# A change to a kernel

A Trainium2 kernel in raw Bass. Each change is traced through the code before it is run; then its result is given, and at the end why.

## The inputs

From the reference program:

~~~python
D_MODEL = 1024
BATCH = 1
SEQ = 256
DEPTH = 1
DEC_BATCH = 8
DEC_SEQ = 4
PAST_LEN = 2048
PAGE_SIZE = 128
HEAD_DIM = 64
ROPE_DIM = HEAD_DIM // 4
ROPE_THETA = 500000.0
SWA_Q_HEADS = 8
SWA_KV_HEADS = 2
SWA_WINDOW = 128
DIL_PAIRS = ((128, 1), (512, 4), (2048, 16))
DIL_KV_HEADS = 4
DIL_Q_HEADS = DIL_KV_HEADS * len(DIL_PAIRS)
DIL_MAX_WINDOW = 2048
MEM_TOKENS = 256
MEM_HEADS = 4
N_BRANCHES = 3
N_EXPERTS = 32
TOP_K = 4
D_FF = D_MODEL
SWIGLU_LIMIT = 7.0
SWIGLU_ALPHA = 1.702
BLOCK = 128
MOE_BLOCK = 128
RMS_EPS = 1e-5
IN_SPLITS = (SWA_Q_HEADS * HEAD_DIM, SWA_KV_HEADS * HEAD_DIM, SWA_KV_HEADS * HEAD_DIM,
             DIL_Q_HEADS * HEAD_DIM, DIL_KV_HEADS * HEAD_DIM, DIL_KV_HEADS * HEAD_DIM,
             MEM_HEADS * HEAD_DIM, N_BRANCHES * D_MODEL)
IN_WIDTH = sum(IN_SPLITS)
kernel_name = 'hybrid_swa_dilated_mem_moe_step'
_drawn_inputs = setup_inputs
def setup_inputs(seed: int = 0) -> dict:
    key = jax.random.key(seed)
    ks = jax.random.split(key, 26)
    f32 = jnp.float32
    def nrm(k, shape, scale):
        return jax.random.normal(k, shape, f32) * scale
    def gain(k, shape):
        return 1.0 + 0.05 * jax.random.normal(k, shape, f32)
    d = D_MODEL
    la = min(SWA_WINDOW, PAST_LEN)
    lb = min(DIL_MAX_WINDOW, PAST_LEN)
    kva = (DEPTH, DEC_BATCH, la, SWA_KV_HEADS, HEAD_DIM)
    kvb = (DEPTH, DEC_BATCH, lb, DIL_KV_HEADS, HEAD_DIM)
    kvm = (DEPTH, DEC_BATCH, MEM_TOKENS, MEM_HEADS, HEAD_DIM)
    wa = SWA_Q_HEADS * HEAD_DIM
    wb = DIL_KV_HEADS * HEAD_DIM
    wc = MEM_HEADS * HEAD_DIM
    return {
        'x_prompt': nrm(ks[0], (BATCH, SEQ, d), 1.0),
        'x_sample': nrm(ks[1], (DEC_BATCH, DEC_SEQ, d), 1.0),
        'cache_swa_k': nrm(ks[2], kva, 1.0),
        'cache_swa_v': nrm(ks[3], kva, 1.0),
        'cache_dil_k': nrm(ks[4], kvb, 1.0),
        'cache_dil_v': nrm(ks[5], kvb, 1.0),
        'cache_mem_k': nrm(ks[6], kvm, 1.0),
        'cache_mem_v': nrm(ks[7], kvm, 1.0),
        'mem_prompt': nrm(ks[8], (BATCH, MEM_TOKENS, d), 1.0),
        'norm_attn': gain(ks[9], (DEPTH, d)),
        'norm_mem': gain(ks[10], (DEPTH, d)),
        'w_in': nrm(ks[11], (DEPTH, d, IN_WIDTH), d ** -0.5),
        'w_mem_kv': nrm(ks[12], (DEPTH, d, 2 * wc), d ** -0.5),
        'sinks': nrm(ks[13], (DEPTH, SWA_Q_HEADS), 0.5),
        'w_br_a': nrm(ks[14], (DEPTH, wa, d), wa ** -0.5),
        'w_br_b': nrm(ks[15], (DEPTH, wb, d), wb ** -0.5),
        'w_br_c': nrm(ks[16], (DEPTH, wc, d), wc ** -0.5),
        'w_out': nrm(ks[17], (DEPTH, d, d), d ** -0.5),
        'norm_ffn': gain(ks[18], (DEPTH, d)),
        'w_router': nrm(ks[19], (DEPTH, d, N_EXPERTS), d ** -0.5),
        'b_router': nrm(ks[20], (DEPTH, N_EXPERTS), 0.01),
        'w_gate_up': nrm(ks[21], (DEPTH, N_EXPERTS, d, 2 * D_FF), d ** -0.5),
        'b_gate_up': nrm(ks[22], (DEPTH, N_EXPERTS, 2 * D_FF), 0.01),
        'w_down': nrm(ks[23], (DEPTH, N_EXPERTS, D_FF, d), D_FF ** -0.5),
        'b_down': nrm(ks[24], (DEPTH, N_EXPERTS, d), 0.01),
        'norm_final': gain(ks[25], (d,)),
    }
def setup_inputs(seed=0):
    import zlib
    import numpy as np
    out = dict(_drawn_inputs(seed))
    spreads = {}
    factors = {'sinks': 8.0, 'b_gate_up': 8.0, 'b_down': 8.0}
    for name, (base, spread) in spreads.items():
        noise = np.random.default_rng([zlib.crc32(name.encode()), seed]).standard_normal(out[name].shape)
        drawn = base * np.exp(spread * noise) if base else spread * noise
        out[name] = jnp.asarray(drawn.astype(out[name].dtype))
    for name, factor in factors.items():
        out[name] = (out[name] * factor).astype(out[name].dtype)
    return out
~~~

## The kernel

This version passes the check below. Parts that the changes do not touch are left out, as marked.

~~~python
from contextlib import ExitStack
import numpy as np
import concourse.bass as bass
from concourse import mybir
F32 = mybir.dt.float32
BF16 = mybir.dt.bfloat16
I32 = mybir.dt.int32
U32 = mybir.dt.uint32
ALU = mybir.AluOpType
ACT = mybir.ActivationFunctionType
AX = mybir.AxisListType
P = 128
D = 1024
KC = D // P
SEQ = 256
NB_S, NQ_S = 8, 4
NS = NB_S * NQ_S
PAST = 2048
HD = 64
NTOK = [P, P, NS]
TOK0 = [0, P, 2 * P]
TT = SEQ + NS
WIN_A = 128
GROUPS = ((128, 1), (512, 4), (2048, 16))
NE = 32
TOPK = 4
BT = 64
NOV = (TT * TOPK) // BT
NBLK = NE + NOV
EPS = 1e-5
LIMIT = 7.0
ALPHA = 1.702
QSCALE = HD ** -0.5
NEG = -1e30
LB, LA, LM = 2048, 128, 256
NKR = 7
GATE0 = 2304
NSM_B = 512 + 512 + 128 + 3 * NS
NSM_A = LA + NS
def constants():
    cols, at = [], {}
    def put(name, a):
        a = np.asarray(a, np.float32).reshape(P, -1)
        at[name] = (sum(c.shape[1] for c in cols), a.shape[1])
        cols.append(a)
# ... lines 46 to 48 left out
    put("tri_incl", (p[:, None] <= p[None, :]))
    put("ones", np.ones((P, P)))
    key = np.arange(SEQ)
    dist = (P + p)[:, None] - key[None, :]
# ... lines 53 to 58 left out
    before = new_i <= i[:, None]
# ... lines 60 to 80 left out
    put("iota_ov", np.broadcast_to(np.arange(NOV), (P, NOV)))
    put("valid", np.stack([np.ones(P), np.ones(P), p < NS], 1))
    return np.ascontiguousarray(np.concatenate(cols, 1)), at
CONST_AT = constants()[1]
NCONST = sum(n for _, n in CONST_AT.values())
def build(nc, d):
    es = ExitStack()
    with es:
        def sb(name, cols, dt=F32):
            return es.enter_context(nc.sbuf_tensor(name, [P, cols], dt))[:, :]
        def sem(name):
            return es.enter_context(nc.semaphore(name))
        SLOT = 2048
        ring = sb("ring", 12 * SLOT)
        cst = sb("cst", NCONST)
        x_tok = sb("x_tok", 3 * D)
        h_tok = sb("h_tok", 3 * D)
        hT = sb("hT", KC * TT)
        kv_tok = sb("kv_tok", 3 * 768)
        mkv_tok = sb("mkv_tok", 2 * 512)
        cring = sb("cring", 2 * 2432)
        qT = sb("qT", 12 * TT)
        kT = sb("kT", 3 * TT)
        mkT = sb("mkT", 2 * LM)
        probs = sb("probs", 2 * 1024)
        pT = sb("pT", 2 * 512)
        w_rt = sb("w_rt", KC * NE)
        stat = sb("stat", 256)
        gains = sb("gains", 3 * KC)
        small = sb("small", 8 + 2 + NE)
        def const(name, n=P):
            a, w = CONST_AT[name]
            return cst[0:n, a:a + w]
        ident = const("ident")
        wblk = [ring[:, i * 2 * SLOT:(i + 1) * 2 * SLOT].rearrange("p (k n) -> p k n", n=512) for i in (0, 1)]
        aux = ring[:, 4 * SLOT:8 * SLOT]
        kTs = aux[:, 0:2432]
        s_probs = aux[:, 2432:4256]
        qw = aux[:, 4256:7136].rearrange("p (u r c n) -> p u r c n", u=2, r=2, c=12)
        qn = aux[:, 7136:7904].rearrange("p (r c n) -> p r c n", r=2, c=12)
        gate_area = ring[:, 8 * SLOT:12 * SLOT]
        gT = gate_area[:, 0:24 * TT].rearrange("p (m t) -> p m t", t=TT)
        mem_tok = gate_area[:, 0:2 * D].rearrange("p (t n) -> p t n", n=D)
        memT = gate_area[:, 2 * D:4 * D].rearrange("p (k t) -> p k t", t=2 * P)
        q_tok = cring[:, 0:3 * 1536].rearrange("p (t n) -> p t n", n=1536)
        cslot = [cring[:, i * 2432:(i + 1) * 2432] for i in (0, 1)]
        x_v = x_tok.rearrange("p (t n) -> p t n", n=D)
        h_v = h_tok.rearrange("p (t n) -> p t n", n=D)
        oT = h_tok[:, 0:8 * TT].rearrange("p (k t) -> p k t", t=TT)
        hT_v = hT.rearrange("p (k t) -> p k t", t=TT)
        kv = kv_tok.rearrange("p (t n) -> p t n", n=768)
        mkv = mkv_tok.rearrange("p (t n) -> p t n", n=512)
        qT_v = qT.rearrange("p (c t) -> p c t", t=TT)
        kT_v = kT.rearrange("p (c t) -> p c t", t=TT)
        mkT_v = mkT.rearrange("p (c t) -> p c t", t=LM)
        pT_s = probs[:, 0:11 * P].rearrange("p (c q) -> p c q", q=P)
        pT_n = probs[0:NS, 11 * P:14 * P].rearrange("p (c q) -> p c q", q=P)
        wrt_v = w_rt.rearrange("p (k e) -> p k e", e=NE)
        gain_v = gains.rearrange("p (g k) -> p g k", k=KC)
        sink_p = small[:, 0:8]
        sink_s = small[:, 8:10]
        b_rt = small[:, 10:10 + NE]
        bias_raw = qT[0:NE, 0:3072]
        bias3 = kv_tok[:, 0:1536].bitcast(BF16)
        rt = qT
        sel = cring[:, 0:192].rearrange("p (t s) -> p t s", s=BT)
        g_min, g_sig, u_clip, act = [cring[:, 192 + 512 * n:704 + 512 * n] for n in range(4)]
        xTe = cring[:, 2240:2752].rearrange("p (k s) -> p k s", s=BT)
        aTe = cring[:, 2752:3264].rearrange("p (q m) -> p q m", m=P)
        y_sb = cring[:, 3264:3776]
        sel_b = cring[0:96, 3776:3808].bitcast(BF16)
        bsel = [cring[:, 3808 + 32 * n:3840 + 32 * n] for n in range(4)]
        ecols = cring[:, 3936:3944]
        sel_d = cring[:, 3944:4040]
        ps = es.enter_context(nc.psum_tensor("ps", [P, 8 * 512], F32))
        def bank(i, n=1):
            return ps[:, i * 512:(i + n) * 512]
        y_dram = nc.dram_tensor("expert_rows", (NBLK * BT, D), F32, kind="Internal").ap()
        names = """x_in mem_in cst_in small_in late_in wblk0_in wblk1_in kc0_in kc1_in
        out_dma copy_dma v_self a_self p_self sumsq root rstd hn_done tr_done tr_evicted proj_done
        proj_evicted rope_done gate_done gate_evicted gates_ready
        scores_done stat_ready exp_done p_ready pt_done pt_evicted pv_done o_evicted
        qw_ready kt_done ktv_evicted kta_evicted s_scores_b s_scores_done s_stat s_exp s_p_ready s_pt_done s_pt_evicted
        s_pv_done s_o_evicted br_done merged wout_done x2_done rt_done rt_evicted rank_lhs rank_done
        nov_done ov_done tables bias_raw_in bias_hi bias_ready
        sel_ready gath_done xt_ready gu_done g_ready sig_ready act_ready at_done at_evicted
        y_done y_evicted y_stored slices_used selb_ready
        gain_in zero_rows gath_in comb fin_done idx_ready""".split()
        S = {n: sem(n) for n in names}
        slice_in = [sem(f"slice{k}_in") for k in range(12)]
        block = es.enter_context(nc.Block())
        W_QKV, W_MEM, W_GATE, W_BR, W_OUT = range(5), 5, range(6, 12), (12, 13), (14, 15)
        wblk_dmas = [4 if i in W_BR else 1 for i in range(16)]
        def wblk_ready(eng, i):
            eng.wait_ge(S[f"wblk{i % 2}_in"], 16 * sum(wblk_dmas[i % 2:i + 1:2]))
        def wait_wblk_used(eng, i):
            if i <= W_MEM:
                eng.wait_ge(S["proj_done"], min(3 * i + 3, 17))
            elif i in W_GATE:
                eng.wait_ge(S["gate_done"], 4 * (i - 5))
            elif i in W_BR:
                eng.wait_ge(S["br_done"], 4 * (i - 11))
            else:
                eng.wait_ge(S["wout_done"], 3 * (i - 13))
        qkv_cols = [(0, 512), (512, 1024), (1024, 1536), (1536, 2048), (2048, 2304)]
        units = [(t, "a", h) for t in (0, 1) for h in (0, 1)] + \
                [(t, "b", h) for t in (0, 1) for h in range(4)] + [(t, "c", 0) for t in (0, 1)]
        NU = len(units)
        C_HEADS = (0, 2, 1, 3)
        def unit_shape(u):
            t, br, _ = units[u]
            nk = 2 * P if br == "c" or t == 1 else P
            return (3 if br == "b" else 4), nk
        def unit_probs(u):
            n, nk = unit_shape(u)
            return probs[:, (u % 2) * 1024:(u % 2) * 1024 + n * nk].rearrange("p (n k) -> p n k", k=nk)
        def unit_psum(u):
            n, nk = unit_shape(u)
            return bank(2 * (u % 2), 2)[:, 0:n * nk].rearrange("p (n k) -> p n k", k=nk)
        def st(u, kind, n=4):
            return stat[:, 12 * u + 4 * kind:12 * u + 4 * kind + n]
        norm_st = stat[:, 180:204]
        s_st = stat[:, 204:256]
        def head_pair(src, t, pair):
            return src[0:NTOK[t], t, pair * P:(pair + 1) * P]
        tr_groups = []
        for t in range(3):
            for c in (0, 4):
                tr_groups.append(([h_v[0:NTOK[t], t, (c + j) * P:(c + j + 1) * P] for j in range(4)],
                                  hT_v[:, c:c + 4, TOK0[t]:TOK0[t] + NTOK[t]], gain_v[:, 0, c:c + 4]))
        for t in range(2):
            for c in (0, 4):
                tr_groups.append(([mem_tok[:, t, (c + j) * P:(c + j + 1) * P] for j in range(4)],
                                  memT[:, c:c + 4, t * P:(t + 1) * P], gain_v[:, 1, c:c + 4]))
        TR_H, TR_Q = 10, 13
        for t in range(3):
            pairs = [head_pair(q_tok, t, n) for n in range(12)]
            for c in (0, 4, 8):
                tr_groups.append((pairs[c:c + 4], qT_v[:, c:c + 4, TOK0[t]:TOK0[t] + NTOK[t]], None))
            tr_groups.append(([head_pair(kv, t, n) for n in range(3)],
                              kT_v[:, 0:3, TOK0[t]:TOK0[t] + NTOK[t]], None))
        tr_groups.append(([mkv[:, t, m * P:(m + 1) * P] for m in range(2) for t in range(2)],
                          mkT_v[:, :, :].rearrange("p c (t n) -> p (c t) n", t=2), None))
        assert len(tr_groups) == TR_H + TR_Q
        def tr_bank(g):
            return bank(6 + g % 2) if g < TR_H else bank(g % 2)
        def tr_view(g):
            pieces, dst, _ = tr_groups[g]
            n = pieces[0].shape[0]
            return tr_bank(g)[:, 0:len(pieces) * n].rearrange("p (c n) -> p c n", n=n)
        def cache_b(s):
            return s[:, 0:NKR * 256].rearrange("p (r n) -> p r n", n=256)
        def cache_a(s):
            return s[:, 1792:1920]
        def cache_c(s):
            return s[:, 1920:2432].rearrange("p (r n) -> p r n", n=256)
        def kt_group(s, gi):
            cb, cc = cache_b(s), cache_c(s)
            return [
                ([cb[:, r, 0:P] for r in range(4)], 0),
                ([cb[:, r, P:2 * P] for r in range(4)], 1024),
                ([cb[:, r, 0:P] for r in range(4, 7)] + [cache_a(s)], 512),
                ([cb[:, r, P:2 * P] for r in range(4, 7)], 1536),
                ([cc[:, r, m * P:(m + 1) * P] for m in range(2) for r in range(2)], 1920),
            ][gi]
        SP = bank(0, 4)
        SC_B = SP[:, 0:NSM_B]
        SC_C = SP[:, NSM_B:NSM_B + LM]
        SC_A = SP[:, 1536:1536 + 2 * NSM_A].rearrange("p (v n) -> p v n", n=NSM_A)
        PR_B = s_probs[:, 0:NSM_B]
        PR_C = s_probs[:, NSM_B:NSM_B + LM]
        PR_A = s_probs[:, NSM_B + LM:NSM_B + LM + 2 * NSM_A].rearrange("p (v n) -> p v n", n=NSM_A)
        SO = bank(6)
        SO_A = SO[:, 0:256].rearrange("p (v j t) -> p v j t", v=2, j=4)
        SO_B = SO[:, 256:384].rearrange("p (m r t) -> p m r t", m=2, r=2)
        SO_C = SO[:, 384:512].rearrange("p (m r t) -> p m r t", m=2, r=2)
        def area(a, *shape):
            n = int(np.prod(shape))
            v = rt[:, a:a + n]
            if len(shape) == 2:
                return v.rearrange("p (a b) -> p a b", b=shape[1])
            if len(shape) == 3:
                return v.rearrange("p (a b c) -> p a b c", b=shape[1], c=shape[2])
            return v
# ... lines 265 to 283 left out
        r_tab = area(2170, NOV + 1).bitcast(I32)
        r_idxf = area(2190, 12)
        r_idx = area(2202, 12).bitcast(U32)
        r_cnt = area(2214, 4)
        r_tot = area(2220, 1)
        g_final = area(2400, D)
        SMALL_IN = 16 * 14
        KV_OUT = 16 * 10
        GATES_FIRST = 4
        GATES_AFTER_BATCH = (0, 2, 4, 6)
        def evict_kt(eng, b, gi, copy, done):
            g = 5 * b + gi
            eng.wait_ge(S["kt_done"], g + 1)
            if b >= 1:
                eng.wait_ge(S["s_scores_b"], b)
            pieces, at = kt_group(cslot[b % 2], gi)
            n = len(pieces) * P
            copy(kTs[:, at:at + n], bank(4 + g % 2)[:, 0:n]).then_inc(S[done], 1)
# ... lines 302 to 331 left out
            def copy_cache():
                if copies:
                    x, b = copies.pop(0)
                    n = (LB - NQ_S) * 256
                    src = d[f"cache_dil_{x}"][0, b].rearrange("r h n -> (r h n)")[NQ_S * 256:]
                    dst = d[f"dil_{x}_s"][0, b].rearrange("r h n -> (r h n)")[0:n]
                    sp.dma_start(dst.rearrange("(a n) -> a n", a=64), src.rearrange("(a n) -> a n", a=64)) \
                        .then_inc(S["copy_dma"], 16)
# ... lines 340 to 353 left out
            def load_slice(k, e):
                dst = ring[:, k * SLOT:(k + 1) * SLOT]
                if k < 8:
                    src = d["w_gate_up"][0, e, k * P:(k + 1) * P, :]
                else:
                    src = d["w_down"][0, e, (k - 8) * 2 * P:(k - 7) * 2 * P, :].rearrange("(c p) n -> p c n", p=P)
                    dst = dst.rearrange("p (c n) -> p c n", c=2)
                return sp.dma_start(dst, src)
# ... lines 362 to 370 left out
            def load_dyn(k, e):
                dst = ring[:, k * SLOT:(k + 1) * SLOT]
                if k < 8:
                    src = d["w_gate_up"][0][bass.ds(e, 1), k * P:(k + 1) * P, :].rearrange("o p n -> (o p) n")
                else:
                    src = d["w_down"][0][bass.ds(e, 1), (k - 8) * 2 * P:(k - 7) * 2 * P, :] \
                        .rearrange("o (c p) n -> (o p) c n", p=P)
                    dst = dst.rearrange("p (c n) -> p c n", c=2)
                return sp.dma_start(dst, src)
            def slice_free(k, b):
                if k < 11:
                    sp.wait_ge(S["slices_used"], 11 * b + (k - 10))
                else:
                    sp.wait_ge(S["y_done"], b)
# ... lines 385 to 397 left out
        @block.gpsimd
        def _(pool):
            chain = [0]
            def link(ins):
                chain[0] += 1
                ins.then_inc(S["p_self"], 1)
                pool.wait_ge(S["p_self"], chain[0])
            pool.dma_start(mem_tok, d["mem_prompt"][0].rearrange("(t p) n -> p t n", p=P)).then_inc(S["mem_in"], 16)
            n_small = 0
            for dst, src in [(gain_v[:, 0, :], d["norm_attn"][0].rearrange("(k p) -> p k", p=P)),
                             (gain_v[:, 1, :], d["norm_mem"][0].rearrange("(k p) -> p k", p=P)),
                             (gain_v[:, 2, :], d["norm_ffn"][0].rearrange("(k p) -> p k", p=P)),
                             (sink_p, d["sinks"].to_broadcast([P, 8])),
                             (b_rt, d["b_router"].to_broadcast([P, NE]))]:
                pool.dma_start(dst, src, allow_slow_non_contiguous=True).then_inc(S["small_in"], 16)
                n_small += 1
            for j in range(4):
                for v in range(2):
                    pool.dma_start(sink_s[32 * j:32 * j + 32, v:v + 1],
                                   d["sinks"][:, 4 * v + j:4 * v + j + 1].to_broadcast([32, 1]),
                                   allow_slow_non_contiguous=True).then_inc(S["small_in"], 16)
                    n_small += 1
            pool.dma_start(wrt_v, d["w_router"][0].rearrange("(k p) e -> p k e", p=P)).then_inc(S["small_in"], 16)
            n_small += 1
            assert 16 * n_small == SMALL_IN
            pool.memset(aux[:, 4256:7904], 0.0).then_inc(S["p_self"], 1)
            chain[0] += 1
            pool.wait_ge(S["p_self"], chain[0])
            pool.dma_start(y_dram[NE * BT:, :].rearrange("(r p) n -> p r n", p=P),
                           aux[:, 4256:4256 + D].unsqueeze(1).to_broadcast([P, NOV * BT // P, D])) \
                .then_inc(S["zero_rows"], 16)
            pool.wait_ge(S["zero_rows"], 16)
            def load_cache(i):
                x, b = "kv"[i // NB_S], i % NB_S
                s, sm = cslot[i % 2], S[f"kc{i % 2}_in"]
                if 2 <= i < NB_S + 2:
                    pool.wait_ge(S["kt_done"], 5 * (i - 1))
                elif i >= NB_S + 2:
                    pool.wait_ge(S["s_pv_done"], i - 1 - NB_S)
                src = d[f"cache_dil_{x}"][0, b].rearrange("r h n -> r (h n)")
                cb = cache_b(s)
                pool.dma_start(cb[:, 0:4, :], src[1536:2048].rearrange("(r p) n -> p r n", p=P)).then_inc(sm, 16)
                far = src[0:1536].rearrange("(r q s) n -> r q s n", r=3, s=16)
                for r in range(3):
                    pool.dma_start(cb[:, 4 + r, :], far[r, :, 0:4, :]).then_inc(sm, 16)
                pool.dma_start(cache_a(s), d[f"cache_swa_{x}"][0, b].rearrange("r h n -> r (h n)")).then_inc(sm, 16)
                pool.dma_start(cache_c(s), d[f"cache_mem_{x}"][0, b].rearrange("(r p) h n -> p r (h n)", p=P)).then_inc(sm, 16)
            pool.wait_ge(S["tr_evicted"], TR_H + TR_Q)
            for r in range(2):
                h = slice(64 * r, 64 * r + 64)
                ins = pool.tensor_copy(qn[h, r, :, :], qT_v[h, :, SEQ:TT])
            ins.then_inc(S["qw_ready"], 1)
            load_cache(0)
            load_cache(1)
            for b in range(NB_S):
                if b >= 2:
                    pool.wait_ge(S["s_scores_b"], b - 1)
                for r in range(2):
                    h = slice(64 * r, 64 * r + 64)
                    ins = pool.tensor_copy(qw[h, b % 2, r, :, 28:32], qT_v[h, :, SEQ + 4 * b:SEQ + 4 * b + 4])
                ins.then_inc(S["qw_ready"], 1)
                if b >= 2:
                    load_cache(b)
            for i in range(NB_S, 2 * NB_S):
                load_cache(i)
            pool.wait_ge(S["s_scores_done"], 1)
            pool.dma_start(bias_raw[:, 0:2048], d["b_gate_up"][0]).then_inc(S["bias_raw_in"], 16)
            pool.dma_start(bias_raw[:, 2048:3072], d["b_down"][0]).then_inc(S["bias_raw_in"], 16)
            pool.wait_ge(S["idx_ready"], 1)
            n_blk = pool.value_load(r_tab[0:1, NOV:NOV + 1], min_val=NE, max_val=NBLK)
            pool.dma_start(g_final, d["norm_final"].unsqueeze(0).to_broadcast([P, D])).then_inc(S["gain_in"], 16)
            pool.wait_ge(S["y_stored"], 32 * n_blk)
            for j in range(3 * TOPK):
                t = j // TOPK
                n = NTOK[t]
                pool.indirect_dma_start(
                    out=ring[0:n, j * D:(j + 1) * D], out_offset=None, in_=y_dram[:, :],
                    in_offset=bass.IndirectOffsetOnAxis(ap=r_idx[0:n, j:j + 1], axis=0),
                ).then_inc(S["gath_in"], 16)
                pool.wait_ge(S["gath_in"], 16 * (j + 1))
        @block.scalar
        def _(act_e):
            chain = [0]
            def link(ins):
                chain[0] += 1
                ins.then_inc(S["a_self"], 1)
                act_e.wait_ge(S["a_self"], chain[0])
            def sumsq_and_scale(src, dst, n_rows, col, junk):
                act_e.activation(junk, src, ACT.Square, accum_out=norm_st[0:n_rows, col:col + 1]).then_inc(S["sumsq"], 1)
            tiles = [(x_v, h_v, t, NTOK[t]) for t in range(3)] + [(mem_tok, mem_tok, t, P) for t in range(2)]
            act_e.wait_ge(S["x_in"], 32)
            act_e.wait_ge(S["v_self"], 1)
            for n, (src, dst, t, rows) in enumerate(tiles):
                if n == 3:
                    act_e.wait_ge(S["mem_in"], 16)
                junk = h_v if n < 3 else memT.rearrange("p k t -> p (k t)").rearrange("p (t n) -> p t n", n=D)
                sumsq_and_scale(src[0:rows, t, :], None, rows, n, junk[0:rows, t, :])
            act_e.wait_ge(S["rstd"], 1)
            act_e.wait_ge(S["sumsq"], 5)
            link(act_e.activation(norm_st[:, 8:13], norm_st[:, 8:13], ACT.Sqrt))
            act_e.sem_inc(S["root"], 1)
            act_e.wait_ge(S["rstd"], 2)
            for n, (src, dst, t, rows) in enumerate(tiles):
                act_e.activation(dst[0:rows, t, :], src[0:rows, t, :], ACT.Copy,
                                 scale=norm_st[0:rows, 16 + n:17 + n]).then_inc(S["hn_done"], 1)
            for n in range(5):
                for t in range(3):
                    act_e.wait_ge(S["proj_done"], 3 * n + t + 1)
                    r = NTOK[t]
                    pb = bank((n % 2) * 3 + t)[0:r, :]
                    q, kvt = q_tok[0:r, t, :], kv[0:r, t, :]
                    if n == 0:
                        ins = act_e.activation(q[:, 0:512].rearrange("p (j v n) -> p v j n", v=2, n=HD),
                                               pb.rearrange("p (v j n) -> p v j n", v=2, n=HD), ACT.Copy, scale=QSCALE)
                    elif n == 1:
                        act_e.activation(kvt[:, 0:128], pb[:, 0:128], ACT.Copy)
                        act_e.activation(kvt[:, 384:512], pb[:, 128:256], ACT.Copy)
                        ins = act_e.activation(q[:, 512:768], pb[:, 256:512], ACT.Copy, scale=QSCALE)
                    elif n == 2:
                        ins = act_e.activation(q[:, 768:1280], pb, ACT.Copy, scale=QSCALE)
                    elif n == 3:
                        act_e.activation(kvt[:, 128:384], pb[:, 0:256], ACT.Copy)
                        ins = act_e.activation(kvt[:, 512:768], pb[:, 256:512], ACT.Copy)
                    else:
                        ins = act_e.activation(q[:, 1280:1536], pb[:, 0:256], ACT.Copy, scale=QSCALE)
                    ins.then_inc(S["proj_evicted"], 1)
            for t in range(2):
                act_e.wait_ge(S["proj_done"], 16 + t)
                act_e.activation(mkv[:, t, :], bank(3 + t), ACT.Copy).then_inc(S["proj_evicted"], 1)
            act_e.wait_ge(S["proj_evicted"], 17)
            act_e.wait_ge(S["rope_done"], 3)
            outs = 0
            for x, (a, b) in (("k", (0, 128)), ("v", (384, 512))):
                act_e.dma_start(d[f"swa_{x}_p"][0, 0].rearrange("r h n -> r (h n)"), kv[:, 1, a:b]).then_inc(S["out_dma"], 16)
                act_e.dma_start(d[f"swa_{x}_s"][0].rearrange("b r h n -> b r (h n)")[:, LA - NQ_S:, :],
                                kv[0:NS, 2, a:b]).then_inc(S["out_dma"], 16)
                outs += 2
            for x, (a, b) in (("k", (128, 384)), ("v", (512, 768))):
                act_e.dma_start(d[f"dil_{x}_p"][0, 0].rearrange("(t p) h n -> p t (h n)", p=P), kv[:, 0:2, a:b]).then_inc(S["out_dma"], 16)
                act_e.dma_start(d[f"dil_{x}_s"][0].rearrange("b r h n -> b r (h n)")[:, LB - NQ_S:, :],
                                kv[0:NS, 2, a:b]).then_inc(S["out_dma"], 16)
                outs += 2
            for x, a in (("k", 0), ("v", 256)):
                act_e.dma_start(d[f"mem_{x}_p"][0, 0].rearrange("(t p) h n -> p t (h n)", p=P),
                                mkv[:, :, a:a + 256]).then_inc(S["out_dma"], 16)
# ... lines 543 to 545 left out
            def evict_gate():
                m = gate_n[0]
                gate_n[0] += 1
                act_e.wait_ge(S["gate_done"], m + 1)
                act_e.activation(gT[:, m, :], bank(7)[:, 0:TT], ACT.Copy).then_inc(S["gate_evicted"], 1)
# ... lines 551 to 566 left out
            def pt_view(u):
                t, br, h = units[u]
                n, nk = unit_shape(u)
                m = 1 if br == "b" else 4
                return bank(4, 2).rearrange("p (c x) -> p c x", x=512)[:, 0:nk // P, 0:m * P], \
                    pT.rearrange("p (c x) -> p c x", x=512)[:, 0:nk // P, 0:m * P]
            def evict_pt(u):
                act_e.wait_ge(S["pt_done"], u + 1)
                if u >= 1:
                    act_e.wait_ge(S["pv_done"], u)
                src, dst = pt_view(u)
                act_e.activation(dst, src, ACT.Copy).then_inc(S["pt_evicted"], 1)
# ... lines 579 to 670 left out
            for t in range(3):
                act_e.wait_ge(S["comb"], 4 * t + 4)
                r = NTOK[t]
                sumsq_and_scale(x_v[0:r, t, :], None, r, t, ring[0:r, (4 * t) * D:(4 * t + 1) * D])
# ... lines 675 to 677 left out
            act_e.sem_inc(S["root"], 1)
            act_e.wait_ge(S["fin_done"], 2)
            act_e.dma_start(d["y_p"][0].rearrange("(t p) n -> p t n", p=P), x_v[:, 0:2, :]).then_inc(S["out_dma"], 16)
            act_e.wait_ge(S["fin_done"], 3)
            act_e.dma_start(d["y_s"].rearrange("b i n -> (b i) n"), x_v[0:NS, 2, :]).then_inc(S["out_dma"], 16)
            act_e.wait_ge(S["out_dma"], KV_OUT + 32)
        @block.tensor
        def _(pe):
            def transposes(g):
                pieces, _, _ = tr_groups[g]
                v = tr_view(g)
                for j, src in enumerate(pieces):
                    n = src.shape[0]
                    ins = pe.transpose(v[:, j, :], src, ident[0:n, 0:n])
                ins.then_inc(S["tr_done"], 1)
# ... lines 693 to 719 left out
            def gate_tile():
                m = gate_n[0]
                gate_n[0] += 1
                blk = 6 + m // 4
                if m % 4 == 0:
                    wblk_ready(pe, blk)
                if m >= 1:
                    pe.wait_ge(S["gate_evicted"], m)
                for k in range(KC):
                    ins = pe.matmul(bank(7)[:, 0:TT], wblk[blk % 2][:, k, (m % 4) * P:(m % 4 + 1) * P],
                                    hT_v[:, k, :], start=(k == 0), stop=(k == KC - 1))
                ins.then_inc(S["gate_done"], 1)
# ... lines 732 to 762 left out
            def p_transposes(u):
                t, br, h = units[u]
                n, nk = unit_shape(u)
                pr = unit_probs(u)
                pe.wait_ge(S["p_ready"], u + 1)
                if u >= 1:
                    pe.wait_ge(S["pt_evicted"], u)
                for c in range(nk // P):
                    for j in range(1 if br == "b" else 4):
                        ins = pe.transpose(bank(4 + c)[:, j * P:(j + 1) * P], pr[:, j, c * P:(c + 1) * P], ident)
                ins.then_inc(S["pt_done"], 1)
# ... lines 774 to 825 left out
                def add(out, lhs, rhs, start):
                    return pe.matmul(out, lhs, rhs, start=start, stop=last, skip_group_check=True)
# ... lines 828 to 934 left out
            for t in range(3):
                for t2 in range(t + 1):
                    ins = pe.matmul(bank(1)[:, t * NE:(t + 1) * NE], const("tri") if t2 == t else const("ones"),
                                    r_mask[:, t2, :], start=(t2 == 0), stop=(t2 == t))
            for t in range(3):
                ins = pe.matmul(bank(1)[0:NE, 128:129], r_mask[:, t, :], const("ones")[:, 0:1],
                                start=(t == 0), stop=(t == 2))
            ins.then_inc(S["rank_done"], 1)
            pe.wait_ge(S["rank_lhs"], 3)
            pe.matmul(bank(2)[:, 0:NE], r_novT[0:NE, :], const("tri", NE)[:, 0:NE], start=True, stop=True)
            pe.matmul(bank(2)[:, NE:2 * NE], r_novT[0:NE, :], const("tri_incl", NE)[:, 0:NE],
                      start=True, stop=True).then_inc(S["ov_done"], 1)
            def gather(b):
                pe.wait_ge(S["sel_ready"], b + 1)
                for c in range(KC):
                    for t in range(3):
                        n = NTOK[t]
                        ins = pe.matmul(bank(6)[:, c * BT:(c + 1) * BT], h_v[0:n, t, c * P:(c + 1) * P],
                                        sel[0:n, t, :], start=(t == 0), stop=(t == 2))
                ins.then_inc(S["gath_done"], 1)
# ... lines 955 to 1003 left out
        def _(v):
            chain = [0]
            def link(ins):
                chain[0] += 1
                ins.then_inc(S["v_self"], 1)
                v.wait_ge(S["v_self"], chain[0])
# ... lines 1010 to 1024 left out
            def evict_tr(g, seq):
                pieces, dst, gain = tr_groups[g]
                v.wait_ge(S["tr_done"], seq + 1)
                src = tr_view(g)
                if gain is None:
                    ins = v.tensor_copy(dst, src)
                else:
                    ins = v.tensor_tensor(dst, src, gain.unsqueeze(2).to_broadcast(list(src.shape)), ALU.mult)
                ins.then_inc(S["tr_evicted"], 1)
# ... lines 1034 to 1038 left out
            for t in range(3):
                v.wait_ge(S["proj_evicted"], 12 + t + 1)
                r = NTOK[t]
                cos = const("cos")[0:r, t * 8:t * 8 + 8]
                sin = const("sin")[0:r, t * 8:t * 8 + 8]
                for src, nh in ((q_tok[0:r, t, 0:1280], 20), (kv[0:r, t, 0:384], 6)):
                    hv = src.rearrange("p (h n) -> p h n", n=HD)
                    x1, x2 = hv[:, :, 0:8], hv[:, :, 8:16]
                    T = [tmp[0:r, n * 160:n * 160 + nh * 8].rearrange("p (h n) -> p h n", n=8) for n in range(4)]
# ... lines 1048 to 1052 left out
                    link(v.tensor_tensor(T[3], x1, sbc, ALU.mult))
                    v.tensor_tensor(x1, T[0], T[1], ALU.subtract)
                    link(v.tensor_tensor(x2, T[2], T[3], ALU.add))
                v.sem_inc(S["rope_done"], 1)
            for n in range(TR_Q):
                evict_tr(TR_H + n, TR_H + n)
            def unit_stats(u):
# ... lines 1060 to 1065 left out
                if br == "a":
                    mask = const("mask_a")[:, 2 * P - nk:].unsqueeze(1).to_broadcast([P, 4, nk])
                    link(v.tensor_tensor(pr, src, mask, ALU.add))
                    link(v.tensor_reduce(st(u, 0), pr, AX.X, ALU.max))
                    sk = sink_p[:, 4 * h:4 * h + 4]
                    link(v.tensor_tensor(st(u, 0), st(u, 0), sk, ALU.max))
                    link(v.tensor_scalar(st(u, 0), st(u, 0), -1.0, None, ALU.mult))
                    link(v.tensor_tensor(st(u, 2), st(u, 0), sk, ALU.add))
                elif br == "b":
                    mask = const("mask_b").rearrange("p (g k) -> p g k", k=2 * P)[:, :, 2 * P - nk:]
                    link(v.tensor_tensor(pr, src, mask, ALU.add))
                    link(v.tensor_reduce(st(u, 0, 1), pr, AX.XY, ALU.max, negate=True))
                else:
                    link(v.tensor_reduce(st(u, 0), src, AX.X, ALU.max, negate=True))
                v.sem_inc(S["stat_ready"], 1)
            def unit_norm(u):
# ... lines 1082 to 1105 left out
            nb, ncc, na = s_st[:, 0:1], s_st[:, 1:2], s_st[:, 2:4]
            link(v.tensor_tensor(PR_B, SC_B, const("smask_b"), ALU.add))
            v.tensor_tensor(PR_A, SC_A, const("smask_a").unsqueeze(1).to_broadcast([P, 2, NSM_A]), ALU.add)
            v.tensor_reduce(nb, PR_B, AX.X, ALU.max, negate=True)
            link(v.tensor_reduce(ncc, SC_C, AX.X, ALU.max, negate=True))
            link(v.tensor_reduce(na, PR_A, AX.X, ALU.max))
            link(v.tensor_tensor(na, na, sink_s, ALU.max))
            link(v.tensor_scalar(na, na, -1.0, None, ALU.mult))
            link(v.tensor_tensor(s_st[:, 8:10], na, sink_s, ALU.add))
# ... lines 1115 to 1140 left out
            for part in range(3):
                dst = bias3[32 * part:32 * part + 32, :]
                link(v.tensor_copy(dst, bias_raw))
                if part < 2:
                    link(v.tensor_tensor(bias_raw, bias_raw, dst, ALU.subtract))
            v.sem_inc(S["bias_ready"], 1)
            for dt in range(8):
# ... lines 1148 to 1164 left out
            for g in range(6):
                pieces, dst, _ = tr_groups[g]
                v.wait_ge(S["tr_done"], TR_H + TR_Q + g + 1)
                src = tr_view(g)
                c = 4 * (g % 2)
                v.tensor_tensor(dst, src, gain_v[:, 2, c:c + 4].unsqueeze(2).to_broadcast(list(src.shape)), ALU.mult) \
                    .then_inc(S["tr_evicted"], 1)
            link(v.memset(rt[:, 0:96], 0.0))
            for t in range(3):
                r = NTOK[t]
                v.wait_ge(S["rt_done"], 3)
                ins = v.tensor_tensor(r_lg[0:r, t, :], bank(0)[0:r, t * NE:(t + 1) * NE], b_rt[0:r, :], ALU.add)
            link(ins)
            for t in range(3):
                link(v.max(r_mx[:, t, :], r_lg[:, t, :]))
                link(v.max_index(r_ix[:, t, :], r_mx[:, t, :], r_lg[:, t, :]))
            link(v.tensor_tensor(r_d4, r_mx[:, :, 0:4], r_mx[:, :, 0:1].to_broadcast([P, 3, 4]), ALU.subtract))
            v.sem_inc(S["rank_lhs"], 1)
            link(v.tensor_copy(r_ixf, r_ix))
            link(v.tensor_copy(r_sum.unsqueeze(1).rearrange("p a b -> p (a b)"), const("valid")))
            link(v.tensor_copy(r_gate, r_ixf[:, :, 0:4]))
            ix12 = r_gate.rearrange("p t j -> p (t j)")
            link(v.tensor_tensor(r_oh, const("iota_e").unsqueeze(1).to_broadcast([P, 12, NE]),
                                 ix12.unsqueeze(2).to_broadcast([P, 12, NE]), ALU.is_equal))
            link(v.tensor_reduce(r_mask, r_oh.rearrange("p (t j) e -> p t e j", j=4), AX.X, ALU.add))
            link(v.tensor_tensor(r_mask, r_mask, const("valid").unsqueeze(2).to_broadcast([P, 3, NE]), ALU.mult))
            v.sem_inc(S["rank_lhs"], 1)
            v.wait_ge(S["nov_done"], 1)
            link(v.tensor_reduce(r_sum, r_d4, AX.X, ALU.add))
            link(v.reciprocal(r_sum, r_sum))
            link(v.tensor_tensor(r_gate, r_d4, r_sum.unsqueeze(2).to_broadcast([P, 3, 4]), ALU.mult))
            v.wait_ge(S["rank_done"], 1)
            link(v.tensor_copy(r_rank.rearrange("p t e -> p (t e)"), bank(1)[:, 0:96]))
            cnt = r_cnt[0:NE, 0:1]
            link(v.tensor_copy(cnt, bank(1)[0:NE, 128:129]))
            nov = r_cnt[0:NE, 1:2]
            link(v.tensor_scalar(nov, cnt, float(BT), None, ALU.is_gt))
            for m in range(2, (TT + BT - 1) // BT):
                link(v.tensor_scalar(r_cnt[0:NE, 2:3], cnt, float(BT * m), None, ALU.is_gt))
                link(v.tensor_tensor(nov, nov, r_cnt[0:NE, 2:3], ALU.add))
            link(v.tensor_scalar(r_novT[0:NE, :], const("ones", NE), nov, None, ALU.mult))
            v.sem_inc(S["rank_lhs"], 1)
            v.wait_ge(S["ov_done"], 1)
            link(v.tensor_copy(r_ovs, bank(2)[:, 0:NE]))
            link(v.tensor_copy(r_ove, bank(2)[:, NE:2 * NE]))
            link(v.tensor_scalar(r_base, r_ovs, float(BT), float(BT * (NE - 1) + 1), ALU.mult, ALU.add))
            link(v.tensor_tensor(r_base, r_base, const("e_base"), ALU.subtract))
            link(v.tensor_scalar(r_ge, r_rank, float(BT), None, ALU.is_ge))
            link(v.tensor_tensor(r_ge, r_ge, r_base.unsqueeze(1).to_broadcast([P, 3, NE]), ALU.mult))
            link(v.tensor_tensor(r_ge, r_ge, r_rank, ALU.add))
            link(v.tensor_tensor(r_ge, r_ge, const("e_base").unsqueeze(1).to_broadcast([P, 3, NE]), ALU.add))
            link(v.tensor_tensor(r_g1, r_ge, r_mask, ALU.mult))
            bcnt, ecur, ecur2 = ecols[:, 0:1], ecols[:, 1:2], ecols[:, 2:3]
            brow = ecols[:, 3:4]
            vt = ecols[:, 4:7]
            cmp_e = bsel[0]
            link(v.memset(bcnt, 0.0))
            link(v.memset(brow, 0.0))
            link(v.tensor_scalar(r_ove, r_ove, float(NE), None, ALU.add))
            PREP = 7
            def prepare(wait_own, done_before):
                wait_own(v.tensor_scalar(sel_d, r_g1.rearrange("p t e -> p (t e)"), brow, 0.0, ALU.subtract, ALU.max))
                wait_own(v.scalar_tensor_tensor(sel_d, sel_d, float(BT), sel_d, ALU.is_le, ALU.mult))
                wait_own(v.tensor_reduce(vt, sel_d.rearrange("p (t e) -> p t e", e=NE), AX.X, ALU.add))
                v.tensor_tensor(sel, const("iota_slot").unsqueeze(1).to_broadcast([P, 3, BT]),
                                vt.unsqueeze(2).to_broadcast([P, 3, BT]), ALU.is_equal).then_inc(S["sel_ready"], 1)
                wait_own(v.tensor_scalar(brow, brow, float(BT), None, ALU.add))
            def bias_rows(wait_own):
                wait_own(v.tensor_scalar(cmp_e, r_ove, bcnt, None, ALU.is_le))
                wait_own(v.tensor_reduce(ecur, cmp_e, AX.X, ALU.add))
                wait_own(v.scalar_tensor_tensor(ecur2, bcnt, float(NE), bcnt, ALU.is_lt, ALU.mult))
                wait_own(v.tensor_tensor(ecur, ecur, ecur2, ALU.add))
                v.tensor_scalar(sel_b[:, :], const("kmod", 96), ecur[0:96, :], None, ALU.is_equal) \
                    .then_inc(S["selb_ready"], 1)
                wait_own(v.tensor_scalar(bcnt, bcnt, 1.0, None, ALU.add))
            prepare(link, None)
            link(v.tensor_tensor(r_cmp[0:1], r_ove[0:1, :].unsqueeze(1).to_broadcast([1, NOV, NE]),
                                 const("iota_ov", 1).unsqueeze(2).to_broadcast([1, NOV, NE]), ALU.subtract))
            link(v.tensor_scalar(r_cmp[0:1], r_cmp[0:1], float(NE), None, ALU.is_le))
            link(v.tensor_reduce(r_exp[0:1, :], r_cmp[0:1], AX.X, ALU.add))
            link(v.tensor_scalar(r_exp[0:1, :], r_exp[0:1, :], float(NE - 1), None, ALU.min))
            link(v.tensor_copy(r_tab[0:1, 0:NOV], r_exp[0:1, :]))
            link(v.tensor_copy(r_tab[0:1, NOV:NOV + 1], r_ove[0:1, NE - 1:NE]))
            g4 = r_tmp.rearrange("p (t j) e -> p t j e", j=4)
            for t in range(3):
                link(v.tensor_tensor(g4[:, t], r_oh.rearrange("p (t j) e -> p t j e", j=4)[:, t],
                                     r_g1[:, t, :].unsqueeze(1).to_broadcast([P, 4, NE]), ALU.mult))
            link(v.tensor_reduce(r_idxf, r_tmp, AX.X, ALU.add))
            link(v.tensor_scalar(r_idxf, r_idxf, -1.0, 0.0, ALU.add, ALU.max))
            link(v.tensor_copy(r_idx, r_idxf))
            v.sem_inc(S["tables"], 1)
            v.sem_inc(S["idx_ready"], 1)
            v.wait_ge(S["gath_done"], 1)
            gain_x = gain_v[:, 2, :].unsqueeze(2).to_broadcast([P, KC, BT])
            xps = bank(6)[:, :].rearrange("p (k s) -> p k s", s=BT)
            v.tensor_tensor(xTe, xps, gain_x, ALU.mult).then_inc(S["xt_ready"], 1)
            bias_rows(link)
            base = chain[0]
            per_block = 3 + 1 + 4 + 1 + 2
            def v_block(b):
                seen = [0]
                def own(ins):
                    seen[0] += 1
                    ins.then_inc(S["v_self"], 1)
                    v.wait_ge(S["v_self"], b * per_block + (base + seen[0]))
                v.wait_ge(S["gath_done"], b + 1)
                prepare(own, None)
                v.wait_ge(S["gu_done"], b + 1)
                v.tensor_scalar(g_min, bank(0), LIMIT, None, ALU.min).then_inc(S["g_ready"], 1)
                own(v.tensor_scalar(u_clip, bank(1), LIMIT, -LIMIT, ALU.min, ALU.max))
                v.wait_ge(S["g_ready"], b + 1)
                own(v.scalar_tensor_tensor(u_clip, u_clip, 1.0, g_min, ALU.add, ALU.mult))
                v.wait_ge(S["sig_ready"], b + 1)
                v.tensor_tensor(act, u_clip, g_sig, ALU.mult).then_inc(S["act_ready"], 1)
                v.wait_ge(S["gath_done"], b + 2)
                v.tensor_tensor(xTe, xps, gain_x, ALU.mult).then_inc(S["xt_ready"], 1)
                v.wait_ge(S["y_done"], b + 1)
                bias_rows(own)
                assert seen[0] == per_block, seen
            with v.Fori(0, NE) as b:
                v_block(b)
            n_blk = v.value_load(r_tab[0:1, NOV:NOV + 1], min_val=NE, max_val=NBLK)
            with v.Fori(NE, NBLK) as b:
                with v.If(b < n_blk):
                    v_block(b)
            for j in range(3 * TOPK):
                t = j // TOPK
                r = NTOK[t]
                v.wait_ge(S["gath_in"], 16 * (j + 1))
                if j % TOPK:
                    v.wait_ge(S["comb"], j)
                v.scalar_tensor_tensor(x_v[0:r, t, :], ring[0:r, j * D:(j + 1) * D],
                                       r_gate[0:r, t, j % TOPK:j % TOPK + 1], x_v[0:r, t, :],
                                       ALU.mult, ALU.add).then_inc(S["comb"], 1)
            tail = [0]
            def tail_link(ins):
                tail[0] += 1
                ins.then_inc(S["late_in"], 1)
                v.wait_ge(S["late_in"], tail[0])
            ms, root, inv = norm_st[:, 0:3], norm_st[:, 8:11], norm_st[:, 16:19]
            v.wait_ge(S["sumsq"], 11)
            tail_link(v.tensor_scalar(ms, ms, 1.0 / D, EPS, ALU.mult, ALU.add))
            tail_link(v.tensor_copy(root, ms))
            v.sem_inc(S["rstd"], 1)
            v.wait_ge(S["root"], 3)
            tail_link(v.reciprocal(inv, root))
            tail_link(v.tensor_tensor(root, inv, inv, ALU.mult))
            tail_link(v.tensor_tensor(root, root, ms, ALU.mult))
            tail_link(v.tensor_scalar(root, root, -0.5, 1.5, ALU.mult, ALU.add))
            tail_link(v.tensor_tensor(inv, inv, root, ALU.mult))
            v.wait_ge(S["gain_in"], 16)
            for t in range(3):
                r = NTOK[t]
                v.scalar_tensor_tensor(x_v[0:r, t, :], x_v[0:r, t, :], inv[0:r, t:t + 1], g_final[0:r, :],
                                       ALU.mult, ALU.mult).then_inc(S["fin_done"], 1)
_INS = ['x_prompt', 'x_sample', 'cache_swa_k', 'cache_swa_v', 'cache_dil_k', 'cache_dil_v', 'cache_mem_k',
        'cache_mem_v', 'mem_prompt', 'norm_attn', 'norm_mem', 'w_in', 'w_mem_kv', 'sinks', 'w_br_a', 'w_br_b',
        'w_br_c', 'w_out', 'norm_ffn', 'w_router', 'b_router', 'w_gate_up', 'b_gate_up', 'w_down', 'b_down',
        'norm_final']
_OUTS = [('y_p', (1, SEQ, D)), ('y_s', (NB_S, NQ_S, D)),
         ('swa_k_p', (1, 1, LA, 2, HD)), ('swa_v_p', (1, 1, LA, 2, HD)),
         ('dil_k_p', (1, 1, SEQ, 4, HD)), ('dil_v_p', (1, 1, SEQ, 4, HD)),
# ... lines 1327 to 1329 left out
def kernel(**inputs):
# ... lines 1331 to 1334 left out
    for name in _INS:
        a = np.ascontiguousarray(inputs[name])
        arrays["in_" + name] = a
        d[name] = nc.dram_tensor("in_" + name, a.shape, mybir.dt.from_np(a.dtype), kind="ExternalInput").ap()
    table, _ = constants()
    arrays["in_consts"] = table
    d["consts"] = nc.dram_tensor("in_consts", table.shape, F32, kind="ExternalInput").ap()
    for name, shape in _OUTS:
        d[name] = nc.dram_tensor("out_" + name, shape, F32, kind="ExternalOutput").ap()
# ... lines 1344 to 1347 left out
~~~

## The check

Each version is built for the chip and then run in the instruction-level simulator with its race detector on. The run must end, and the outputs must be finite and agree with the reference within bounds. A version can fail by a data race, a semaphore race, a deadlock, NaN or inf, wrong values, a read of memory that it has not written, or a refusal by the build. The simulator fills memory that was never written with NaN and refuses most reads of bytes that still belong to an earlier tile.

## Change 1, to the kernel above

~~~diff
--- before.py
+++ after.py
@@ -165,7 +165,7 @@
         nov_done ov_done tables bias_raw_in bias_hi bias_ready
         sel_ready gath_done xt_ready gu_done g_ready sig_ready act_ready at_done at_evicted
         y_done y_evicted y_stored slices_used selb_ready
-        gain_in zero_rows gath_in comb fin_done idx_ready""".split()
+        gain_in zero_rows rows_ready gath_in comb fin_done idx_ready""".split()
         S = {n: sem(n) for n in names}
         slice_in = [sem(f"slice{k}_in") for k in range(12)]
         block = es.enter_context(nc.Block())
@@ -467,6 +467,8 @@
             n_blk = pool.value_load(r_tab[0:1, NOV:NOV + 1], min_val=NE, max_val=NBLK)
             pool.dma_start(g_final, d["norm_final"].unsqueeze(0).to_broadcast([P, D])).then_inc(S["gain_in"], 16)
             pool.wait_ge(S["y_stored"], 32 * n_blk)
+            pool.tensor_tensor(r_idx, r_idxf, const("ones")[:, 0:3 * TOPK], ALU.subtract).then_inc(S["rows_ready"], 1)
+            pool.wait_ge(S["rows_ready"], 1)
             for j in range(3 * TOPK):
                 t = j // TOPK
                 n = NTOK[t]
@@ -1234,9 +1236,9 @@
                 wait_own(v.tensor_reduce(ecur, cmp_e, AX.X, ALU.add))
                 wait_own(v.scalar_tensor_tensor(ecur2, bcnt, float(NE), bcnt, ALU.is_lt, ALU.mult))
                 wait_own(v.tensor_tensor(ecur, ecur, ecur2, ALU.add))
+                wait_own(v.tensor_scalar(bcnt, bcnt, 1.0, None, ALU.add))
                 v.tensor_scalar(sel_b[:, :], const("kmod", 96), ecur[0:96, :], None, ALU.is_equal) \
                     .then_inc(S["selb_ready"], 1)
-                wait_own(v.tensor_scalar(bcnt, bcnt, 1.0, None, ALU.add))
             prepare(link, None)
             link(v.tensor_tensor(r_cmp[0:1], r_ove[0:1, :].unsqueeze(1).to_broadcast([1, NOV, NE]),
                                  const("iota_ov", 1).unsqueeze(2).to_broadcast([1, NOV, NE]), ALU.subtract))
@@ -1250,8 +1252,7 @@
                 link(v.tensor_tensor(g4[:, t], r_oh.rearrange("p (t j) e -> p t j e", j=4)[:, t],
                                      r_g1[:, t, :].unsqueeze(1).to_broadcast([P, 4, NE]), ALU.mult))
             link(v.tensor_reduce(r_idxf, r_tmp, AX.X, ALU.add))
-            link(v.tensor_scalar(r_idxf, r_idxf, -1.0, 0.0, ALU.add, ALU.max))
-            link(v.tensor_copy(r_idx, r_idxf))
+            link(v.tensor_scalar(r_idxf, r_idxf, 1.0, None, ALU.max))
             v.sem_inc(S["tables"], 1)
             v.sem_inc(S["idx_ready"], 1)
             v.wait_ge(S["gath_done"], 1)
~~~

### Trace

1. The diff, in order.
 - Hunk 1 adds the semaphore name `rows_ready`.
 - Hunk 2 adds, on the gpsimd queue after the `y_stored` wait, a subtract from `r_idxf` and the "ones" constant into `r_idx`, then a wait on `rows_ready`.
 - Hunk 3 moves the `bcnt` increment in `bias_rows` ahead of the `sel_b` write.
 - Hunk 4 turns "add -1, max 0" on `r_idxf` into "max 1", and drops the vector copy into `r_idx`.

2. Semaphore supply. The printed names come to a little over a hundred, and the twelve `slice{k}_in` join them. The Trainium skill's overview page gives 256 per NeuronCore, of which some are reserved, so one more fits. `rows_ready` is incremented once and waited on once, on one queue, outside any loop. Only that increment can meet its wait.

3. Arithmetic of the split. Before: max(x - 1, 0). After: max(x, 1) on vector, then minus 1 on gpsimd. For x = 0 both give 0; for x = 1 both give 0; for x = 3200 both give 3199. NOV = 288*4/64 = 18, so NBLK = 50 and `y_dram` has 3200 rows. The values are small whole numbers, exact in fp32, never negative, and fit uint32.

4. Operands of the new instruction. `r_idx` is `area(2202, 12)` viewed as U32, [128, 12]. `r_idxf` is `area(2190, 12)`, F32 [128, 12]. `const("ones")[:, 0:3 * TOPK]` is columns 0 to 11 of a [128, 128] constant. All three shapes agree, everything is in SBUF, and no operand is in PSUM, which gpsimd cannot reach. The inputs are F32, so this is the ordinary fp32 elementwise path with a converting write. The skill's exact-integer note concerns all-integer adds and does not apply.

5. Does gpsimd read `r_idxf` after it is final? The vector code issues `link(v.tensor_scalar(r_idxf, r_idxf, 1.0, None, ALU.max))`; `link` waits for completion on `v_self`, and only then comes `v.sem_inc(S["idx_ready"], 1)`. Gpsimd has `pool.wait_ge(S["idx_ready"], 1)` before the value load and hence before the new subtract. The constant table was read by vector instructions completed before that same increment. Both reads are ordered.

6. Can `r_idxf` be overwritten before this later read? Its columns are 2190 to 2201. `r_tab` holds 2170 to 2188, `r_idx` 2202 to 2213, `r_cnt` 2214 to 2217, and `g_final` 2400 to 3423. The `g_final` DMA, possibly still in flight, touches neither operand. `v_block` writes `sel_d`, `ecols`, `sel`, `bsel[0]`, `sel_b`, `xTe`, `act` and clips, all in `cring`. The other routing areas (lines 265 to 283) are left out, but no printed vector write to a routing area follows `idx_ready`. Earlier use of these bytes as `bias_raw` ended in linked vector operations.

7. Who reads `r_idx`? Only the indirect gathers, through `ap=r_idx[0:n, j:j + 1]`. The subtract increments `rows_ready` on completion, and the wait precedes j = 0. All twelve columns are written there, so j = 0, j = 6 and j = 11 (n = 32) each find data. The core-to-core hazard on gpsimd is covered by that wait.

8. Hunk 3: does `sel_b` see changed data? It reads `ecur` and "kmod", not `bcnt`. The earlier readers of `bcnt`, `cmp_e` and `ecur2`, have both been waited for before the increment. Trip 0 starts with bcnt = 0 and ends at 1 as before; a trip at b = 20 sees 21 and leaves 22.

9. What protects `sel_b` now that no own-wait follows it? Its consumer waits on `selb_ready`, attached to the write itself. `ecur` is rewritten only in the next `bias_rows`, after four waits in `prepare`, two on `u_clip`, and `y_done`. Vector is strict FIFO, so those completions follow the `sel_b` instruction. `prepare` writes `brow`, ecols column 3, and `vt`, columns 4 to 6, while `ecur` is column 1. The next rewrite of `sel_b` still comes after `y_done` at b + 2. The PE reader lies in lines left out, but that gate is unchanged.

10. Counts on `v_self`. `prepare` has 4 own-waits, the clips 2, `bias_rows` 4 + 1: 11 = `per_block`. The linked setup is one shorter, but `base = chain[0]` is taken afterwards, so block b still waits from the true total. The printed foreign wait on `v_self` is ScalarE's early value 1, untouched.

11. Weighing. The riskiest new access is gpsimd's late read of `r_idxf` with the write of `r_idx`; it is closed by `pool.wait_ge(S["idx_ready"], 1)` in front and `pool.wait_ge(S["rows_ready"], 1)` behind. The reorder and the shorter chain keep every count. A residual doubt is the left-out area table. The version is expected to pass.

Verdict before the run: it passes the check (chance of passing: 91 in 100).

### Result

The version was refused by the build.

~~~text
AssertionError: tensor_tensor on nc.gpsimd: an integer subtract needs in0, in1 and out of one dtype, got dt.float32, dt.float32 and dt.uint32 (neuron-cc: NCC_EBIR028 "Integer TensorTensor operation subtract requires matching dtypes for all operands"); convert first, or use nc.vector.tensor_tensor
  line 1345, in kernel: build(nc, d)
  line 398, in build: @block.gpsimd
  line 470, in _: pool.tensor_tensor(r_idx, r_idxf, const("ones")[:, 0:3 * TOPK], ALU.subtract).then_inc(S["rows_ready"], 1)
~~~

## Trying a fix

The message refuses the new gpsimd `tensor_tensor`: an integer subtract needs in0, in1 and out of one dtype, and it got float32, float32 and uint32. `r_idxf` and the "ones" constant are float32; `r_idx` is `area(2202, 12)` with `.bitcast(U32)`. Hunk 2's subtract line sets this off by combining arithmetic and conversion. Before the change the vector engine subtracted in fp32, and a separate `tensor_copy` converted. Step 4 took the mixed form for the ordinary fp32 path. A repair that keeps the `tensor_tensor` on gpsimd has to subtract in one dtype and still give the gathers uint32 indices. Subtracting in place in `r_idxf`, then copying into `r_idx`, keeps both jobs on gpsimd after `y_stored`; converting the inputs first would also need a uint32 table of ones. No other printed gpsimd `tensor_tensor` has this slip.

~~~diff
--- before.py
+++ after.py
@@ -468,6 +468,8 @@
             pool.dma_start(g_final, d["norm_final"].unsqueeze(0).to_broadcast([P, D])).then_inc(S["gain_in"], 16)
             pool.wait_ge(S["y_stored"], 32 * n_blk)
-            pool.tensor_tensor(r_idx, r_idxf, const("ones")[:, 0:3 * TOPK], ALU.subtract).then_inc(S["rows_ready"], 1)
+            pool.tensor_tensor(r_idxf, r_idxf, const("ones")[:, 0:3 * TOPK], ALU.subtract).then_inc(S["rows_ready"], 1)
             pool.wait_ge(S["rows_ready"], 1)
+            pool.tensor_copy(r_idx, r_idxf).then_inc(S["rows_ready"], 1)
+            pool.wait_ge(S["rows_ready"], 2)
             for j in range(3 * TOPK):
                 t = j // TOPK
~~~

All three operands of the subtract are now float32, so the dtype refusal goes. The wait for 1 orders the copy's read after the subtract, and the wait for 2 orders the first gather after the copy; the second increment comes after the first wait. Whole numbers up to 3199 convert exactly. New risks are the in-place write of `r_idxf`, whose last printed vector use precedes `idx_ready`, and a fault the refusal hid, perhaps in the reordered `bias_rows`. Both look small. Chance of passing: 90 in 100.

The patched version passed the check.

The run confirms the repair: the build accepts the all-float32 subtract and the separate copy, and the simulated outputs pass; the patched version was not run on a chip. The patch cures the fault. Subtracting in one dtype was not the only way: the message also offers `nc.vector.tensor_tensor`, which was not tried here. The patch gives up only the change's single-instruction form, since the -1 and the conversion both stay on gpsimd. The run passed with the `bias_rows` reorder in place, but no run tested that hunk alone.

## Why change 1 failed

The rule comes from the build's message: an integer subtract issued as `tensor_tensor` on `nc.gpsimd` takes one dtype for both inputs and the output. The uint32 output alone makes this subtract count as an integer one. Before the change the vector engine did the -1 with a `tensor_scalar` whose input and output were both `r_idxf`, and a separate `tensor_copy` made `r_idx`, so no gpsimd `tensor_tensor` was involved.

On a chip. The build refuses this version, so no program exists and nothing reaches a chip.

The trace in hindsight. Step 4 went wrong. It wrote down "`r_idx` is `area(2202, 12)` viewed as U32" and F32 inputs, then let the instruction through as "the ordinary fp32 elementwise path with a converting write". That a two-input gpsimd subtract may convert on its write was assumed. The Trainium skill's GPSIMD page says that an add with both inputs and the output all one 32-bit integer dtype is exact, and that the ordinary path computes in fp32; step 4 went from the second statement to a converting write, which does not follow from it.

The removed code gave a hint: `link(v.tensor_scalar(r_idxf, r_idxf, -1.0, 0.0, ALU.add, ALU.max))` stayed in F32, and `link(v.tensor_copy(r_idx, r_idxf))` did the conversion alone. Merging arithmetic and conversion on another engine was the new thing to doubt. Step 11 ranked the ordering of `r_idxf` as the riskiest point instead.

The recount of `per_block` in step 10 as 4 + 2 + 5 = 11 stands. Two smaller statements were wrong without affecting the verdict. In step 2, the printed names come to 81, or 82 with `rows_ready` and 94 with the twelve `slice{k}_in`, not a little over a hundred. In step 8, it is the `bias_rows(link)` call before the loop that takes `bcnt` from 0 to 1; the loop trip at b = 0 sees 1 and leaves 2, in line with the 21 and 22 given there for b = 20.

To carry over. For an integer subtract issued as `tensor_tensor` on `nc.gpsimd`, compare the dtypes of both inputs and the output: all three must be one dtype, and a float32 subtract into a uint32 tile is refused. Convert in a separate instruction or, as the message offers, use `nc.vector.tensor_tensor`.
